# RMS inverse computed as a compact [128, 128] tile and spread to all partitions through DRAM, with the first feed-forward and short-conv rounds reordered around it

A Trainium2 kernel in raw Bass, reviewed for correctness before it was run.

## The reference

~~~python
import math
import jax, jax.numpy as jnp
from jax import lax
import numpy as np
D_MODEL = 1024
BATCH = 1
SEQ = 512
DEPTH = 2
CHUNK = 64
Q_BLOCK = 128
N_HEADS = 8
QK_NOPE_DIM = 128
QK_ROPE_DIM = 64
V_HEAD_DIM = 128
Q_LORA_RANK = 512
KV_LORA_RANK = 256
ROPE_THETA = 10000.0
MAX_POS_OFFSET = 16384
CONV_WIDTH = 3
D_FF = ((8 * D_MODEL // 3 + 255) // 256) * 256
RMS_EPS = 1e-6
N_MLA_LAYERS = (DEPTH + 1) // 2
N_CONV_LAYERS = DEPTH // 2
MLA_IN_DIM = Q_LORA_RANK + KV_LORA_RANK + QK_ROPE_DIM
kernel_name = "hybrid_mla_shortconv_swiglu_trunk"
def rms_norm(x, g):
    xf = x.astype(jnp.float32)
    y = xf * lax.rsqrt(jnp.mean(xf * xf, axis=-1, keepdims=True) + RMS_EPS)
    return (y * g.astype(jnp.float32)).astype(x.dtype)
def rope_tables(positions):
    inv_freq = 1.0 / (ROPE_THETA ** (jnp.arange(0, QK_ROPE_DIM, 2, dtype=jnp.float32) / QK_ROPE_DIM))
    ang = positions.astype(jnp.float32)[..., None] * inv_freq
    return jnp.cos(ang), jnp.sin(ang)
def apply_rope(x, cos, sin):
    xf = x.astype(jnp.float32)
    x1, x2 = jnp.split(xf, 2, axis=-1)
    out = jnp.concatenate([x1 * cos - x2 * sin, x1 * sin + x2 * cos], axis=-1)
    return out.astype(x.dtype)
def chunk_causal_mla_attention(q_n, q_r, k_n, k_r, v):
    bsz, seq, h, _ = q_n.shape
    nb = seq // Q_BLOCK
    scale = 1.0 / math.sqrt(QK_NOPE_DIM + QK_ROPE_DIM)
    qn_b = q_n.reshape(bsz, nb, Q_BLOCK, h, QK_NOPE_DIM).transpose(1, 0, 2, 3, 4)
    qr_b = q_r.reshape(bsz, nb, Q_BLOCK, h, QK_ROPE_DIM).transpose(1, 0, 2, 3, 4)
    k_chunk = jnp.arange(seq) // CHUNK
    def one_block(args):
        qn, qr, blk = args
        q_chunk = (blk * Q_BLOCK + jnp.arange(Q_BLOCK)) // CHUNK
        s = (jnp.einsum('bqhd,bkhd->bhqk', qn, k_n).astype(jnp.float32)
             + jnp.einsum('bqhd,bkd->bhqk', qr, k_r).astype(jnp.float32)) * scale
        mask = k_chunk[None, :] <= q_chunk[:, None]
        s = jnp.where(mask[None, None], s, jnp.float32(-1e30))
        p = jax.nn.softmax(s, axis=-1).astype(v.dtype)
        return jnp.einsum('bhqk,bkhd->bqhd', p, v)
    out = lax.map(one_block, (qn_b, qr_b, jnp.arange(nb)))
    return out.transpose(1, 0, 2, 3, 4).reshape(bsz, seq, h, V_HEAD_DIM)
def mla_mixer(h, positions, w_in, g_cq, g_ckv, w_uq, w_ukv, w_o):
    bsz, seq, _ = h.shape
    proj = h @ w_in
    c_q = proj[..., :Q_LORA_RANK]
    c_kv = proj[..., Q_LORA_RANK:Q_LORA_RANK + KV_LORA_RANK]
    k_r = proj[..., Q_LORA_RANK + KV_LORA_RANK:]
    c_q = rms_norm(c_q, g_cq)
    c_kv = rms_norm(c_kv, g_ckv)
    q = (c_q @ w_uq).reshape(bsz, seq, N_HEADS, QK_NOPE_DIM + QK_ROPE_DIM)
    q_n, q_r = q[..., :QK_NOPE_DIM], q[..., QK_NOPE_DIM:]
    kv = (c_kv @ w_ukv).reshape(bsz, seq, N_HEADS, QK_NOPE_DIM + V_HEAD_DIM)
    k_n, v = kv[..., :QK_NOPE_DIM], kv[..., QK_NOPE_DIM:]
    cos, sin = rope_tables(positions)
    q_r = apply_rope(q_r, cos[:, :, None, :], sin[:, :, None, :])
    k_r = apply_rope(k_r, cos, sin)
    attn = chunk_causal_mla_attention(q_n, q_r, k_n, k_r, v)
    return attn.reshape(bsz, seq, N_HEADS * V_HEAD_DIM) @ w_o
def short_conv_mixer(h, w_in, conv_w, w_out):
    bcx = h @ w_in
    b_gate = bcx[..., :D_MODEL]
    c_gate = bcx[..., D_MODEL:2 * D_MODEL]
    xp = bcx[..., 2 * D_MODEL:]
    u = c_gate * xp
    u_conv = lax.conv_general_dilated(
        u, conv_w[:, None, :].astype(u.dtype), window_strides=(1,),
        padding=[(CONV_WIDTH - 1, 0)], dimension_numbers=('NWC', 'WIO', 'NWC'),
        feature_group_count=D_MODEL)
    return (b_gate * u_conv) @ w_out
def swiglu(h, w_gate, w_up, w_down):
    return (jax.nn.silu(h @ w_gate) * (h @ w_up)) @ w_down
def setup_inputs(seed: int = 0) -> dict:
    key = jax.random.key(seed)
    ks = jax.random.split(key, 24)
    def w(k, shape, fan_in):
        return jax.random.normal(k, shape, jnp.float32) * (fan_in ** -0.5)
    def gain(k, shape):
        return 1.0 + 0.05 * jax.random.normal(k, shape, jnp.float32)
    x = jax.random.normal(ks[0], (BATCH, SEQ, D_MODEL), jnp.float32)
    offset = jax.random.randint(ks[1], (BATCH, 1), 0, MAX_POS_OFFSET, dtype=jnp.int32)
    positions = (offset + jnp.arange(SEQ, dtype=jnp.int32)[None, :]).astype(jnp.int32)
    L_a, L_b = N_MLA_LAYERS, N_CONV_LAYERS
    return {
        "x": x,
        "positions": positions,
        "mla_norm": gain(ks[2], (L_a, D_MODEL)),
        "mla_w_in": w(ks[3], (L_a, D_MODEL, MLA_IN_DIM), D_MODEL),
        "mla_g_cq": gain(ks[4], (L_a, Q_LORA_RANK)),
        "mla_g_ckv": gain(ks[5], (L_a, KV_LORA_RANK)),
        "mla_w_uq": w(ks[6], (L_a, Q_LORA_RANK, N_HEADS * (QK_NOPE_DIM + QK_ROPE_DIM)), Q_LORA_RANK),
        "mla_w_ukv": w(ks[7], (L_a, KV_LORA_RANK, N_HEADS * (QK_NOPE_DIM + V_HEAD_DIM)), KV_LORA_RANK),
        "mla_w_o": w(ks[8], (L_a, N_HEADS * V_HEAD_DIM, D_MODEL), N_HEADS * V_HEAD_DIM),
        "conv_norm": gain(ks[9], (L_b, D_MODEL)),
        "conv_w_in": w(ks[10], (L_b, D_MODEL, 3 * D_MODEL), D_MODEL),
        "conv_w": w(ks[11], (L_b, CONV_WIDTH, D_MODEL), CONV_WIDTH),
        "conv_w_out": w(ks[12], (L_b, D_MODEL, D_MODEL), D_MODEL),
        "ffn_norm": gain(ks[13], (DEPTH, D_MODEL)),
        "ffn_w_gate": w(ks[14], (DEPTH, D_MODEL, D_FF), D_MODEL),
        "ffn_w_up": w(ks[15], (DEPTH, D_MODEL, D_FF), D_MODEL),
        "ffn_w_down": w(ks[16], (DEPTH, D_FF, D_MODEL), D_FF),
        "final_norm": gain(ks[17], (D_MODEL,)),
    }
def reference(x, positions, mla_norm, mla_w_in, mla_g_cq, mla_g_ckv, mla_w_uq,
              mla_w_ukv, mla_w_o, conv_norm, conv_w_in, conv_w, conv_w_out,
              ffn_norm, ffn_w_gate, ffn_w_up, ffn_w_down, final_norm):
    h = x
    for i in range(DEPTH):
        j = i // 2
        if i % 2 == 0:
            h = h + mla_mixer(rms_norm(h, mla_norm[j]), positions, mla_w_in[j],
                              mla_g_cq[j], mla_g_ckv[j], mla_w_uq[j], mla_w_ukv[j], mla_w_o[j])
        else:
            h = h + short_conv_mixer(rms_norm(h, conv_norm[j]), conv_w_in[j],
                                     conv_w[j], conv_w_out[j])
        h = h + swiglu(rms_norm(h, ffn_norm[i]), ffn_w_gate[i], ffn_w_up[i], ffn_w_down[i])
    return rms_norm(h, final_norm)
_drawn_inputs = setup_inputs
def setup_inputs(seed=0):
    import zlib
    import numpy as np
    out = dict(_drawn_inputs(seed))
    spreads = {}
    factors = {'mla_norm': 3.256,
     'mla_g_cq': 5.611,
     'mla_g_ckv': 3.639,
     'ffn_norm': 3.196,
     'conv_norm': 4.398}
    for name, (base, spread) in spreads.items():
        noise = np.random.default_rng([zlib.crc32(name.encode()), seed]).standard_normal(out[name].shape)
        drawn = base * np.exp(spread * noise) if base else spread * noise
        out[name] = __import__('jax').numpy.asarray(drawn.astype(out[name].dtype))
    for name, factor in factors.items():
        out[name] = (out[name] * factor).astype(out[name].dtype)
    return out
~~~

## The kernel before

This version passed the check below.

Parts that the change does not touch are left out, as marked.

~~~python
from collections import Counter
from contextlib import ExitStack, contextmanager
import math
import numpy as np
import concourse.bass as bass
from concourse import mybir
F32 = mybir.dt.float32
F32R = mybir.dt.float32r
I32 = mybir.dt.int32
ALU = mybir.AluOpType
ACT = mybir.ActivationFunctionType
AX_X = mybir.AxisListType.X
ds = bass.ds
P = 128
SEQ = 512
TOK = SEQ // P
D = 1024
KD = D // P
HEADS, NOPE, ROPE, VDIM = 8, 128, 64, 128
QRANK, KVRANK = 512, 256
KQ, KKV = QRANK // P, KVRANK // P
D_FF = (8 * D // 3 + 255) // 256 * 256
KF = D_FF // P
CONV = 3
EPS = 1e-6
SCALE = 1.0 / math.sqrt(NOPE + ROPE)
HALF = ROPE // 2
SLOT = KD * 2 * P
PAIRS = HEADS // 2
UQ_N = KQ * 2 * (NOPE + ROPE)
UKV_N = KKV * 2 * (NOPE + VDIM)
LAST_K = [range(0, 8), range(8, 14), range(14, KF)]
PARTS_FIRST = [(0, 0), (0, 1), (1, 0), (1, 1), (0, 2), (2, 0), (1, 2), (2, 1), (2, 2)]
DOWN_ORDER = [PARTS_FIRST + [(3, 0), (3, 2), (3, 1)]] * 2
PART_N = [len(ks) * 2 * P for ks in LAST_K]
DOWN_SIZES = [[PART_N[i] for _, i in order] for order in DOWN_ORDER]
VEC_ROWS = [("mla_norm", KD), ("mla_g_cq", KQ), ("mla_g_ckv", KKV), ("ffn_norm0", KD), ("conv_norm", KD),
            ("ffn_norm1", KD), ("final_norm", KD), ("conv_w", CONV * KD)]
VEC = {}
for _name, _rows in VEC_ROWS:
    VEC[_name] = sum(r for _, r in VEC_ROWS[:len(VEC)])
N_VEC = sum(r for _, r in VEC_ROWS)
FREQ, SIGN, HALF_PI, HEAD_MASK = N_VEC, N_VEC + 1, N_VEC + 2, N_VEC + 3
N_COLS = N_VEC + 5
PT_STEP = 3 * P
QN, QR = 0, 2 * SEQ
KN = QR + SEQ
VV = KN + 2 * SEQ
PT = [VV + TOK * 2 * VDIM, VV + TOK * 2 * VDIM + TOK * PT_STEP + P]
MASK_K = PT[0]
MID_TILES = -(-(PT[1] + TOK * PT_STEP) // SEQ)
CKV = (HEADS - KKV) * SEQ
K_PAIRS = KD // 2
HT = SEQ // 2
BLOCK = K_PAIRS * P
X_B11, X_B12, X_B21, X_B22, X_T1, X_T2, X_T3, X_T4, X_FORMS = range(9)
X_PAIR = X_FORMS * HT
TILE_BYTES = SEQ * 4
PHASE = 256
PLACE = 32
SUMS_AT = [0, 6 * TILE_BYTES]
FORMS_AT = 12 * TILE_BYTES + PLACE
INNER_AT = FORMS_AT + 2 * K_PAIRS * X_PAIR * 4 + PHASE
INNER_HI_AT = PLACE
HELD = 5
MIXER_IN_AT = 2 * MID_TILES * TILE_BYTES + PLACE
MID_AT = [i * MID_TILES * TILE_BYTES + PLACE for i in range(2)]
TAIL_HI_AT, TAIL_LO_AT = ([FORMS_AT + n * TILE_BYTES for n in at] for at in ((10, 14, 2, 6), (12, 8, 4, 0)))
MIX_AT = INNER_AT + 2 * KD * TILE_BYTES
CONV_AT = HEAD_OUT_AT = (INNER_AT, INNER_AT + KD * TILE_BYTES)
SIN_AT, SQ_AT, *SECOND_AT, SOFTMAX_AT = (INNER_AT + (2 * KD + i) * TILE_BYTES for i in range(5))
ARENA = INNER_AT + KF * TILE_BYTES
INNER_TAIL_AT = [FORMS_AT + n * TILE_BYTES for n in (10, 18)]
DOWN_SUMS_AT = [FORMS_AT - PLACE + PHASE + n * TILE_BYTES for n in (26, 29)]
PI_BELOW = 3.1415925
ROUND = 1.5 * 2.0 ** 23
FIRST_K = ((0, 1), (1, 2), (2, 3), (3, 5), (5, KD))
FIRST_N = 3 * P
FIRST_PIECES = [(int(k0 >= 5), (k0 - 5 * (k0 >= 5)) * FIRST_N, (k1 - 5 * (k0 >= 5)) * FIRST_N) for k0, k1 in FIRST_K]
X_BY_ACT = 2
WARM_UP = 13
MASKED = -float(2.0 ** 93)
Q_BANKS, K_BANKS, V_BANKS, TURNED, HEAD_BANKS = (4, 5, 6), (1, 2), (4, 5), ((7, 0, 1, 3), (7, 0, 6, 0)), (3, 7)
LATENT_BANKS, KEY_BANK, CQ_BANKS = (4, 5), 6, (1, 2, 0, 3)
W_O_BANKS, DOWN_BANKS, CONV_OUT_BANKS = ((4, 5), (2, 6)), ((4, 5), (6, 7)), ((4, 5), (6, 7))
GATE_BANK, UP_BANK = 4, 0
LEFT_BANKS, HALF_BANKS = (4, 5, 7, 6), (7, 5)
ROUND_USES = dict(b0=5, b1=4, b2=3, b3=4, b4=2, b5=2, b6=2, b7=3)
PROB = [[h * 1280 + x for x in (0, 128, 384, 768)] for h in range(2)]
# ... lines 90 to 122 left out
def build(nc, x, head_in, positions, weights_in, out):
    with ExitStack() as ctx:
        def sb(name, cols, dt=F32):
            return ctx.enter_context(nc.sbuf_tensor(name, [P, cols], dt))
        def sem(name):
            return ctx.enter_context(nc.semaphore(name))
# ... lines 129 to 134 left out
        assert (nc.sbuf_base - arena_at) % PHASE == 0
        def placed(name, at, cols, dt=F32R):
            return nc.alloc_sbuf_tensor_at(name, [P, cols], dt, offset=arena_at + at)
        a_hi, a_lo = (placed(n, MIXER_IN_AT + i * KD * TILE_BYTES, KD * SEQ) for i, n in enumerate(("a_hi", "a_lo")))
# ... lines 139 to 151 left out
        inner_tail_hi = placed("inner_tail_hi", INNER_TAIL_AT[0], KD * SEQ)
        inner_tail, inner_tail_lo = placed("inner_tail", INNER_TAIL_AT[1], KD * SEQ, F32), placed("inner_tail_lo", INNER_TAIL_AT[1], KD * SEQ)
        DOWN_SUMS = tuple(placed(n, at, 3 * BLOCK) for n, at in zip(("down_s_hi", "down_s_lo"), DOWN_SUMS_AT))
        second = [placed(f"second{h}", SECOND_AT[h], SEQ) for h in range(2)]
        sin, sq = placed("sin", SIN_AT, SEQ, F32), placed("sq", SQ_AT, SEQ, F32)
        raw = [sb(f"raw{s}", SLOT) for s in range(2)]
        split_slots = [sb(f"split{s}", 2 * SLOT + (PHASE, PLACE)[s] // 4, F32R) for s in range(2)]
        block_hi, block_lo = ([t[:, i * SLOT:(i + 1) * SLOT] for t in split_slots] for i in range(2))
        w_hi, w_lo = ([t[:, PLACE // 4 + i * SLOT:PLACE // 4 + (i + 1) * SLOT] for t in split_slots] for i in range(2))
        work = sb("work", 6 * SEQ)
        cos = sb("cos", SEQ)
        rstd = sb("rstd", SEQ)
        acc = sb("acc", SEQ)
        ident, ones_r = sb("ident", P), sb("ones", P, F32R)
        ones = ones_r[:, :].bitcast(F32)
        acc_hi, acc_lo = (placed(n, SUMS_AT[1] + (4 + i) * TILE_BYTES, SEQ) for i, n in enumerate(("acc_hi", "acc_lo")))
        row_max, exp_bias, row_sum, row_inv = (placed(n, SOFTMAX_AT + 32 * i, 8, F32)
                                               for i, n in enumerate(("row_max", "exp_bias", "row_sum", "row_inv")))
        (token_rms, token_sum, x_scale, x_scale2, latent_sum, latent_rms, latent_scale, query_sum, query_scale) = (
            numbers[:, k * TOK:(k + 1) * TOK] for k in range(9))
        eps, act_scratch = numbers[:, 9 * TOK:9 * TOK + 1], numbers[:, 9 * TOK + 1:9 * TOK + 2]
        bank = [ctx.enter_context(nc.psum_tensor(f"bank{b}", [P, SEQ], F32)) for b in range(8)]
        A, MID, HEAD_OUT = (a_hi, a_lo), (mid_hi, mid_lo), (oo_hi, oo_lo)
        CONV_IN, INNER, X = (u_hi, u_lo), (inner_hi, inner_lo), (x_hi, x_lo)
        TAIL_FORMS = list(zip(tail_hi, tail_lo))
        LATENT = tuple(t[:, CKV:CKV + KKV * SEQ] for t in HEAD_OUT)
# ... lines 178 to 204 left out
        SWAPPED = ((slice(0, ROPE), slice(ROPE, P)), (slice(ROPE, P), slice(0, ROPE)))
        OWN, OTHER = ([[slice(half + g * HALF, half + (g + 1) * HALF) for half in (0, ROPE)] for g in order] for order in ((0, 1), (1, 0)))
# ... lines 207 to 228 left out
        taps_started = sem("taps_started")
        query_squares_added = sem("query_squares_added")
        squares_added = sem("squares_added")
        acc_high, acc_split = sem("acc_high"), sem("acc_split")
        stat_summed = sem("stat_summed")
        key_rotated = sem("key_rotated")
        key_rest, key_ready = sem("key_rest"), sem("key_ready")
        rotated = sem("rotated")
        token_scales = sem("token_scales")
        tile_summed = sem("tile_summed")
        rms_spread = sem("rms_spread")
        rms_done = sem("rms_done")
        silu_done = sem("silu_done")
        angles_ready, trig_done = sem("angles_ready"), sem("trig_done")
        masks_cleared, query_mask, key_mask = sem("masks_cleared"), sem("query_mask"), sem("key_mask")
        key_masked, second_ready = sem("key_masked"), sem("second_ready")
        ones_made, ident_made = sem("ones_made"), sem("ident_made")
        keys_done = sem("keys_done")
        rope_ready = sem("rope_ready")
        scores_done = sem("scores_done")
        max_ready = sem("max_ready")
        rotary_done = sem("rotary_done")
        first_query_done = sem("first_query_done")
        inverse_ready = sem("inverse_ready")
        probs_ready = sem("probs_ready")
# ... lines 254 to 276 left out
        def _(sp):
            T = Tally()
            def load(s, c, n=SLOT, unused=False):
                k = T.add(f"slot{s}")
                if not unused:
                    wait(sp, w_split[s], k - 1)
                sp.dma_start(raw[s][:, 0:n].rearrange("p (o n) -> p o n", o=1),
                             weights_in[ds(c, 1), :, 0:n].rearrange("o p n -> p o n")).then_inc(raw_loaded[s], 16)
            def loads(c0, rounds, sizes):
                per = len(sizes)
                with T.loop(sp, rounds, slot0=per // 2, slot1=per // 2) as i:
                    for k, n in enumerate(sizes):
                        load(k % 2, i * per + (c0 + k), n)
                return c0 + rounds * per
            def load_piece(i):
                sl, c0, c1 = FIRST_PIECES[i]
                sp.dma_start(loaded_piece(i), weights_in[sl, :, c0:c1]).then_inc(piece_loaded[i], 16)
            def load_tokens(j):
                sp.dma_start(x_tokens[j], x[j * P:(j + 1) * P, :]).then_inc(tokens_loaded[j], 16)
            for i in range(len(FIRST_K)):
                load_piece(i)
                if i >= X_BY_ACT:
                    sp.dma_start(head[:, x_columns(i)], head_in[:, x_columns(i)]).then_inc(x_loaded[i], 16)
            T.add("slot0")
            T.add("slot1")
            load(0, 2, unused=True)
            for j in range(TOK - 1):
                load_tokens(j)
            load(1, 3, unused=True)
            sp.wait_ge(tokens_squared, 1)
            load_tokens(TOK - 1)
            for c, n in [(4, UQ_N), (5, UKV_N)]:
                load(c % 2, c, n)
            c = loads(6, PAIRS - 1, [UQ_N, UKV_N])
            c = loads(c, 2, [SLOT] * 2)
            for layer in range(2):
                c = loads(c, KF // 2, [SLOT] * 2)
                for k, n in enumerate(DOWN_SIZES[layer]):
                    load(k % 2, c + k, n)
                c += len(DOWN_SIZES[layer])
                if layer == 0:
                    c = loads(c, 8, [SLOT] * 2)
            for j in range(TOK - 1):
                sp.wait_ge(left_ready, j + 1)
                sp.wait_ge(right_ready, j + 1)
                sp.dma_start(out[j * P:(j + 1) * P, :], xT[:, j * D:(j + 1) * D]).then_inc(out_stored, 16)
            sp.wait_ge(left_ready, TOK)
            sp.dma_start(out[(TOK - 1) * P:, 0:SEQ], y_half(TOK - 1, 0)).then_inc(out_stored, 16)
            sp.wait_ge(out_stored, 16 * (TOK + 1))
        @block.gpsimd
        def _(pool):
            pool.wait_ge(piece_hi, 4)
            pool.dma_start(sin[:, :].bitcast(I32), positions.partition_broadcast(P)).then_inc(positions_loaded, 16)
            n = [0]
# ... lines 331 to 348 left out
            for to, of in SWAPPED:
                do(pool.tensor_tensor(part[to, :], key[of, :], sin[of, :], ALU.mult))
            pool.tensor_tensor(turned_key, turned_key, part, ALU.add).then_inc(key_rotated, 1)
            for m in range(2, KQ):
                add_query_squares(m)
# ... lines 354 to 356 left out
            for h in range(2):
                for rows in OWN[h]:
                    pool.tensor_copy(second[h][rows, :], tile(work, 5)[rows, :]).then_inc(second_ready, 1)
                    seconds[0] += 1
                    pool.wait_ge(second_ready, seconds[0])
            pool.wait_ge(key_mask, 2)
            for h in range(2):
                pool.wait_ge(key_ready, h + 1)
                rows = OTHER[h][0]
                pool.tensor_copy(tile(a_lo, KQ + KKV + h)[rows, :], mid_lo[rows, MASK_K:MASK_K + SEQ]).then_inc(key_masked, 1)
                pool.wait_ge(key_masked, h + 1)
            def split(s, n=SLOT):
                pool.wait_ge(hi_split[s], T.add(f"slot{s}") - 1)
                pool.tensor_tensor(w_lo[s][:, 0:n], raw[s][:, 0:n], w_hi[s][:, 0:n], ALU.subtract).then_inc(w_split[s], 1)
            T = Tally()
# ... lines 372 to 381 left out
        def _(pe):
            T = Tally()
# ... lines 384 to 404 left out
            def k_tiles(s, banks, buf, ks, first, last, ready=None, n0=0):
# ... lines 406 to 413 left out
                return mm
            def stat(b, tiles):
                T.add("added", tiles)
                pe.wait_ge(acc_split, T.add("acc"))
                open_bank(b)
                pe.matmul(bank[b][:, :], ones_r[:, :], acc_hi[:, :], start=True, stop=False, skip_group_check=True)
                pe.matmul(bank[b][:, :], ones_r[:, :], acc_lo[:, :], start=False, stop=True, skip_group_check=True).then_inc(stat_summed, 1)
            def token_stat(b, squares):
                open_bank(b)
                for j in range(TOK):
                    mm = pe.matmul(bank[b][:, j:j + 1], squares[:, j * P:(j + 1) * P], ones[:, 0:1], start=True, stop=True)
                mm.then_inc(stat_summed, 1)
            def spread(b, diagonals):
                open_bank(b)
# ... lines 428 to 503 left out
            def scores():
# ... lines 505 to 507 left out
                for h in range(2):
                    pe.wait_ge(drained[Q_BANKS[h]], queries[h])
                    pe.wait_ge(drained[K_BANKS[h]], keys[h])
                    for qi in range(TOK):
                        L = (qi + 1) * P
# ... lines 513 to 671 left out
            def ffn(made, last=False):
# ... lines 673 to 690 left out
                last_tiles(1, plain1, LAST_K[1])
                pe.wait_ge(operand_ready, made + KF)
                pe.wait_ge(inner_split, T.add("inner_forms", K_PAIRS))
                winograd(0, 0, inner_block, DOWN_SUMS)
# ... lines 695 to 732 left out
            def token_sums(h):
                pe.wait_ge(half_squared, h + 1)
                for j in range(2 * h, 2 * h + 2):
                    for squares, first in ((acc, True), (tile(work, 5), False)):
                        mm = pe.matmul(bank[6][:, j:j + 1], squares[:, j * P:(j + 1) * P], ones[:, 0:1], start=first, stop=not first,
                                       skip_group_check=True)
                mm.then_inc(stat_summed, 1)
            def turn_right(h):
                for j in range(2 * h, 2 * h + 2):
# ... lines 742 to 764 left out
            turn_left(2)
            turn_left(3)
        @block.scalar
        def _(act):
            T = Tally()
            def split(s, n=SLOT):
                k = T.add(f"slot{s}")
                act.wait_ge(raw_loaded[s], (k - 1) * 16)
                act.wait_ge(chunk_done[s], k - 1)
                act.activation(w_hi[s][:, 0:n], raw[s][:, 0:n], ACT.Copy).then_inc(hi_split[s], 1)
            def rms(b, width):
                act.wait_ge(stat_summed, T.add("stat"))
                act.activation(bank[b][:, :], bank[b][:, :], ACT.Sqrt, bias=eps[:, 0:1], scale=1.0 / width).then_inc(rms_done, 1)
            def token_rms_of(b, width):
                act.wait_ge(stat_summed, T.add("stat"))
                act.activation(token_rms[:, :], bank[b][:, 0:TOK], ACT.Sqrt, bias=eps[:, 0:1], scale=1.0 / width).then_inc(drained[b], 1)
            def take(dst, src, scale=1.0):
                act.activation(dst, src, ACT.Copy, scale=scale).then_inc(hi_taken, 1)
            def square(src, dst, ring):
                if ring:
                    wait(act, squares_added, max(0, T.add("added") - ring))
                act.activation(dst, src, ACT.Square).then_inc(squared, 1)
            def acc_high_part():
                act.wait_ge(squares_added, T.now("added"))
                act.activation(acc_hi[:, :], acc[:, :], ACT.Copy).then_inc(acc_high, 1)
# ... lines 790 to 822 left out
            act.wait_ge(tokens_squared, TOK)
            act.activation(token_rms[:, :], token_sum[:, :], ACT.Sqrt, bias=eps[:, 0:1], scale=1.0 / D).then_inc(rms_done, 1)
            act.wait_ge(drained[7], T.add("b7"))
            act.activation(latent_rms[:, :], latent_sum[:, :], ACT.Sqrt, bias=eps[:, 0:1], scale=1.0 / KVRANK).then_inc(rms_done, 1)
            split(1)
            act.wait_ge(rms_spread, 1)
            act.activation(sq[:, :], bank[7][:, :], ACT.Copy).then_inc(drained[7], 1)
            act.wait_ge(rms_spread, 2)
            act.activation(rstd[:, :], bank[0][:, :], ACT.Copy).then_inc(drained[0], 1)
            act.wait_ge(angles_ready, 1)
            act.activation(sin[:, :], cos[:, :], ACT.Sin, scale=vec[:, SIGN:SIGN + 1]).then_inc(trig_done, 1)
            act.activation(cos[:, :], cos[:, :], ACT.Abs).then_inc(trig_done, 1)
            act.wait_ge(trig_done, 2)
            act.activation(cos[:, :], cos[:, :], ACT.Sin, bias=vec[:, HALF_PI:HALF_PI + 1], scale=-1.0).then_inc(trig_done, 1)
            idle_sqrt()
            for t, b in enumerate(LATENT_BANKS):
# ... lines 839 to 874 left out
            def exps(h):
                for qi in range(TOK):
                    act.wait_ge(max_ready, T.add("max"))
                    k, L = h * TOK + qi, (qi + 1) * P
                    act.activation(work[:, PROB[h][qi]:PROB[h][qi] + L], bank[qi][:, 0:L], ACT.Exp, bias=exp_bias[:, k:k + 1],
                                   scale=query_scale[:, qi:qi + 1], accum_out=row_sum[:, k:k + 1]).then_inc(drained[qi], 1)
            def normalised(h):
                for qi in range(TOK):
                    act.wait_ge(inverse_ready, T.add("inverse"))
                    k, pr = h * TOK + qi, work[:, PROB[h][qi]:PROB[h][qi] + (qi + 1) * P]
                    act.activation(pr, pr, ACT.Copy, scale=row_inv[:, k:k + 1]).then_inc(probs_ready, 1)
            def turned(h, tiles):
                for qi in tiles:
# ... lines 888 to 893 left out
            def second_queries():
                for h in range(2):
                    for rows in OWN[h]:
                        act.activation(second[h][rows, :], tile(work, 5)[rows, :], ACT.Copy).then_inc(second_ready, 1)
            query_of(0, 0)
            rotary_queries()
            query_of(0, 1)
            act.wait_ge(key_rest, 1)
            for h in range(2):
                act.activation(tile(a_lo, KQ + KKV + h), tile(work, 2), ACT.Copy,
                               scale=vec[:, HEAD_MASK + h:HEAD_MASK + h + 1]).then_inc(key_ready, 1)
            keys()
            split(0, UQ_N)
            act.wait_ge(drained[7], T.add("b7"))
            act.activation(token_rms[:, :], query_sum[:, :], ACT.Sqrt, bias=eps[:, 0:1], scale=1.0 / QRANK).then_inc(rms_done, 1)
            T.add("stat", 2)
            act.activation(act_scratch[:, :], eps[:, :], ACT.Exp)
# ... lines 911 to 948 left out
            def x_operands(k, banks, norm, split_next):
# ... lines 950 to 957 left out
                for h, b in enumerate(banks):
                    act.wait_ge(drained[b], T.add(f"b{b}"))
                    act.activation(tile(buf, h), tile(xT, 2 * k + h), ACT.Copy, scale=gain(norm, 2 * k + h)).then_inc(x_scaled, 1)
                act.wait_ge(x_scaled, T.add("scaled", 2))
                part_hi(0)
# ... lines 963 to 970 left out
            def silu(m):
                act.wait_ge(gate_scaled, T.add("gated"))
                act.activation(tile(work, 3 + m), tile(work, 3 + m), ACT.Silu).then_inc(silu_done, 1)
            def blocks_hi(s):
                k = T.add(f"slot{s}")
                act.wait_ge(formed[s], T.add(f"formed{s}"))
                act.wait_ge(chunk_done[s], k - 1)
                act.activation(block_hi[s][:, :], raw[s][:, :], ACT.Copy).then_inc(hi_split[s], 1)
            def sums_hi_of(s, dst=None):
                act.activation((dst or s_hi[s])[:, :], sums, ACT.Copy).then_inc(sums_hi[s], 1)
            def copy(g, n):
                b = (GATE_BANK, UP_BANK)[g] + (n == 5)
                act.wait_ge(product_done[n], T.add(f"p{n}"))
                act.activation(copies[g][(1, 5, 6).index(n)], bank[b][:, 0:HT], ACT.Copy).then_inc(product_copied, 1)
            def copy_last(g, s):
                b = (GATE_BANK, UP_BANK)[g]
                act.wait_ge(drained[b + 2], T.add(f"b{b + 2}"))
# ... lines 988 to 990 left out
            def inner_his(ms, ready):
                for m in ms:
                    if m > 1:
                        act.wait_ge(inner_ready, ready + m - 1)
                    take(tile(inner_hi, m), tile(inner, m))
            def gate(copy_first=False):
                if copy_first:
                    copy(0, 1)
# ... lines 999 to 1006 left out
                copy_last(0, 0)
            def up(copy_first=False):
                if copy_first:
                    copy(1, 1)
# ... lines 1011 to 1035 left out
            def down(layer):
                split(0)
                split(1, PART_N[1])
                for k in range(K_PAIRS):
                    cols = slice(k * 2 * SEQ, (k + 1) * 2 * SEQ)
                    act.wait_ge(inner_formed, layer * K_PAIRS + k + 1)
                    act.activation(inner_tail_hi[:, cols], inner_tail[:, cols], ACT.Copy).then_inc(inner_tail_high, 1)
                block_forms_hi(0)
                split(1)
# ... lines 1045 to 1077 left out
                pair_squares(3)
                acc_high_part()
                split(1)
                conv_scaled(3)
                conv_tail_hi(3)
                banks_used(dict(b0=3, b1=3, b2=3, b3=3, b4=2, b5=2, b6=2, b7=2))
            def ffn(layer):
                acc_high_part()
                idle_sqrt()
                rms(4, D)
                blocks_hi(0)
                sums_hi_of(0)
                act.wait_ge(drained[1], T.add("b1"))
                for m in range(2):
                    act.activation(tile(work, 3 + m), tile(work, 3 + m), ACT.Silu).then_inc(silu_done, 1)
                banks_used(dict(b0=1, b2=1, b3=1, b4=1))
                rest = KF // 2 - 1
                gate(copy_first=True)
                up(copy_first=True)
                gate()
                up(copy_first=True)
                with T.loop(act, rest - 3, slot0=1, slot1=1, formed0=1, formed1=1, p1=2, p5=2, p6=2, gated=2, b0=1, b2=1, b4=1, b6=1):
                    gate()
                    up()
                gate()
                split(0)
                copy(1, 1)
                copy(1, 5)
                silu(0)
                silu(1)
                ready = layer * (KF - 2)
                inner_his(range(2), ready)
                copy(1, 6)
                inner_his(range(2, HELD), ready)
                copy_last(1, 1)
                inner_his(range(HELD, 12), ready)
                split(1, PART_N[1])
                inner_his(range(12, KF), ready)
                banks_used({f"b{b}": rest for g in (GATE_BANK, UP_BANK) for b in (g + 1, g + 3)})
                down(layer)
            mixer_out(W_O_BANKS, "ffn_norm0")
            ffn(0)
            idle_sqrt()
            T.add("x", K_PAIRS)
            act.wait_ge(stat_summed, T.add("stat"))
            act.activation(rstd[:, :], bank[6][:, :], ACT.Sqrt, bias=eps[:, 0:1], scale=1.0 / D).then_inc(drained[6], 1)
            banks_used(dict(b6=1))
            def taps(m):
                for b in range(2):
                    act.wait_ge(u_made, m + b + 1)
                    act.activation(mix_y[b], mix_u[b], ACT.Copy, scale=tap(CONV - 1, m + b)).then_inc(taps_started, 1)
            def mixed_hi(m):
                for b in range(2):
                    act.wait_ge(mix_made, m + b + 1)
                    take(tile(u_hi, m + b), mix_b[b])
            blocks_hi(0)
            sums_hi_of(0)
            split(1)
# ... lines 1136 to 1171 left out
            def half_rms(h):
                act.wait_ge(stat_summed, T.add("stat"))
                act.activation(token_rms[:, 2 * h:2 * h + 2], bank[6][:, 2 * h:2 * h + 2], ACT.Sqrt, bias=eps[:, 0:1],
                               scale=1.0 / D).then_inc(drained[6], 1)
            def right(j):
                act.wait_ge(token_scaled, j // 2 + 1)
                act.wait_ge(right_turned, j + 1)
                act.activation(y_half(j, 1), bank[j][:, :], ACT.Copy, scale=query_scale[:, j:j + 1]).then_inc(right_ready, 1)
            half_square(0)
            half_rms(0)
# ... lines 1182 to 1190 left out
        def _(v):
            T = Tally()
            def do(instruction):
                instruction.then_inc(step, 1)
                T.add("step")
            def settle():
                v.wait_ge(step, T.now("step"))
            def drain(b, instruction):
                instruction.then_inc(drained[b], 1)
                T.add(f"b{b}")
# ... lines 1201 to 1203 left out
            def all_ready():
                v.wait_ge(operand_ready, T.now("operand"))
            def landed(*banks):
                for b in banks:
                    v.wait_ge(drained[b], T.now(f"b{b}"))
            def done(s, before=0):
                v.wait_ge(chunk_done[s], T.now(f"slot{s}") - before)
            def split(s, n=SLOT):
                v.wait_ge(hi_split[s], T.add(f"slot{s}") - 1)
                v.tensor_tensor(w_lo[s][:, 0:n], raw[s][:, 0:n], w_hi[s][:, 0:n], ALU.subtract).then_inc(w_split[s], 1)
# ... lines 1214 to 1224 left out
                do(v.memset(acc[:, :], 0.0))
                settle()
            def acc_rest():
                v.wait_ge(acc_high, T.add("acc"))
                v.tensor_tensor(acc_lo[:, :], acc[:, :], acc_hi[:, :], ALU.subtract).then_inc(acc_split, 1)
            def add_squares(buffers):
                for buf in buffers:
                    wait(v, squares_added, T.now("added"))
                    v.wait_ge(squared, T.add("squared"))
                    T.add("added")
                    v.tensor_tensor(acc[:, :], acc[:, :], buf, ALU.add).then_inc(squares_added, 1)
            def inverse_rms(b):
                v.wait_ge(rms_done, T.add("rms"))
                drain(b, v.reciprocal(rstd[:, :], bank[b][:, :]))
                landed(b)
            def scaled(m, b):
                drain(b, v.tensor_tensor(tile(work, m), bank[b][:, :], rstd[:, :], ALU.mult))
            def taken():
                v.wait_ge(hi_taken, T.add("taken"))
            def lo(dst, src, hi):
                return v.tensor_tensor(dst, src, hi, ALU.subtract)
            def rotate(dst, tmp, src, b=None):
                do(v.tensor_tensor(dst, src, cos[:, :], ALU.mult))
                for to, of in SWAPPED:
                    part = v.tensor_tensor(tmp[to, :], src[of, :], sin[of, :], ALU.mult)
                    if to.start and b is not None:
                        drain(b, part)
# ... lines 1252 to 1256 left out
                T.add("rotated")
            def diagonals(dst, scale):
                for j in range(TOK):
                    v.tensor_scalar(dst[:, j * P:(j + 1) * P], ident[:, :], scale[:, j:j + 1], None, ALU.mult).then_inc(token_scales, 1)
            def small(instruction):
                do(instruction)
# ... lines 1263 to 1298 left out
            less_turns(2048.0)
            v.wait_ge(rms_done, T.add("rms"))
            small(v.reciprocal(x_scale[:, :], token_rms[:, :]))
            small(v.tensor_tensor(x_scale2[:, :], x_scale[:, :], x_scale[:, :], ALU.mult))
            v.wait_ge(stat_summed, 1)
            drain(7, v.tensor_tensor(latent_sum[:, :], bank[7][:, 0:TOK], x_scale2[:, :], ALU.mult))
            v.wait_ge(rms_done, T.add("rms"))
            small(v.reciprocal(latent_scale[:, :], latent_rms[:, :]))
            small(v.tensor_tensor(latent_scale[:, :], latent_scale[:, :], x_scale[:, :], ALU.mult))
# ... lines 1308 to 1407 left out
            rotary_rest()
            v.wait_ge(stat_summed, 2)
            drain(7, v.tensor_tensor(query_sum[:, :], bank[7][:, 0:TOK], x_scale2[:, :], ALU.mult))
            keys()
            v.wait_ge(rms_done, T.add("rms"))
            small(v.reciprocal(query_scale[:, :], token_rms[:, :]))
            small(v.scalar_tensor_tensor(query_scale[:, :], query_scale[:, :], SCALE, x_scale[:, :], ALU.mult, ALU.mult))
# ... lines 1415 to 1478 left out
            def x_rest_of(k, n):
                half = X_PAIR // 2
                cols, own = slice(k * X_PAIR + n * half, k * X_PAIR + (n + 1) * half), slice(n * half, (n + 1) * half)
                v.wait_ge(x_hi_made, T.add("x"))
                v.tensor_tensor(x_lo[:, cols], x_form[k % 2][:, own], x_hi[:, cols], ALU.subtract).then_inc(x_split, 1)
            def mixer_out(all_banks, scale=None):
                for c in range(K_PAIRS):
                    banks = all_banks[c % 2]
# ... lines 1487 to 1502 left out
            def forms(s):
# ... lines 1504 to 1512 left out
                settle()
                v.tensor_tensor(s4, a12, s2, ALU.subtract).then_inc(formed[s], 1)
            def forms_split(s, sums_of=None):
                v.wait_ge(hi_split[s], T.add(f"slot{s}") - 1)
                v.tensor_tensor(block_lo[s][:, :], raw[s][:, :], block_hi[s][:, :], ALU.subtract).then_inc(w_split[s], 1)
                hi, rest = sums_of or (s_hi[s], s_lo[s])
                v.wait_ge(sums_hi[s], T.add(f"sums{s}"))
                v.tensor_tensor(rest[:, :], sums, hi[:, :], ALU.subtract).then_inc(sums_split[s], 1)
            def plain_round():
                forms(0)
                done(0)
                inverse_rms(4)
                scaled(3, 0)
                scaled(4, 1)
                forms_split(0)
                forms(1)
                done(1)
                for b in range(2):
                    v.wait_ge(silu_done, T.add("silu"))
                    drain(2 + b, v.tensor_tensor(tile(inner, b), bank[2 + b][:, :], tile(work, 3 + b), ALU.mult))
                landed(2, 3)
            def gate_times_rms(m, banks):
                landed(*banks)
                t = tile(work, 3 + m)
                v.tensor_tensor(t, t, rstd[:, :], ALU.mult).then_inc(gate_scaled, 1)
            def top_left(g, dst):
                v.wait_ge(product_copied, T.add("copied"))
# ... lines 1540 to 1608 left out
            def inner_tail_rest(k):
                cols = slice(k * 2 * SEQ, (k + 1) * 2 * SEQ)
                v.wait_ge(inner_tail_high, T.add("inner_tail"))
                v.tensor_tensor(inner_tail_lo[:, cols], inner_tail[:, cols], inner_tail_hi[:, cols], ALU.subtract).then_inc(inner_split, 1)
            def down_corners(s):
                v.wait_ge(product_copied, T.add("copied"))
# ... lines 1615 to 1755 left out
            def conv_mix(m):
# ... lines 1757 to 1766 left out
                v.wait_ge(mix_made, m + 2)
            def drained_part(tiles, b0, scale):
                for b in range(2):
                    drain(b0 + b, v.tensor_tensor(tiles[b], bank[b0 + b][:, :], scale, ALU.mult))
# ... lines 1771 to 1776 left out
                v.wait_ge(drained[b], T.add(f"b{b}"))
                do(v.tensor_tensor(b_half(1, 1), copies[1][0], copies[1][1], ALU.add))
                drain(b + 3, v.tensor_tensor(b_half(1, 0), bank[b + 3][:, 0:HT], copies[1][0], ALU.add))
                settle()
                landed(b + 1, b + 2, b + 3)
            def next_forms(s):
                for n in range(2):
                    wait(v, sums_split[n], T.now(f"sums{n}"))
                forms(s)
            forms(0)
            conv_tail_rest(3)
            done(0)
            forms_split(0)
            v.wait_ge(drained[6], T.add("b6"))
            do(v.reciprocal(rstd[:, :], rstd[:, :]))
            settle()
            do(v.tensor_tensor(rstd2, rstd[:, :], rstd[:, :], ALU.mult))
            settle()
            drained_part(mix_y, 2, rstd2)
            done(1)
            for b in range(2):
                drain(b, v.tensor_copy(mix_b[b], bank[b][:, :]))
            landed(0, 1)
            split(1)
            next_forms(0)
            top_left(0, u_half)
            top_right(0, u_half)
            corners(0)
# ... lines 1805 to 1845 left out
            def token_scale(h):
                v.wait_ge(drained[6], T.add("b6"))
                v.reciprocal(query_scale[:, 2 * h:2 * h + 2], token_rms[:, 2 * h:2 * h + 2]).then_inc(token_scaled, 1)
            def left(j):
                v.wait_ge(token_scaled, j // 2 + 1)
# ... lines 1851 to 1861 left out
            left(3)
def columns(w, cols):
    return w.reshape(-1, P, w.shape[1])[:, :, cols].transpose(1, 0, 2).reshape(P, -1)
def block_order(chunk):
# ... lines 1866 to 1901 left out
def kernel(**inputs):
# ... lines 1903 to 1912 left out
    constants = np.stack([np.tile(freq, P // HALF), np.repeat([1, -1], P // 2), np.full(P, math.pi / 2),
                          np.tile(np.repeat([1, 0], HALF), 2), np.tile(np.repeat([0, 1], HALF), 2)])
# ... lines 1915 to 1923 left out
    args = {n: nc.dram_tensor(n, a.shape, mybir.dt.from_np(a.dtype), kind="ExternalInput").ap() for n, a in arrays.items()}
    out = nc.dram_tensor("out", (SEQ, D), F32, kind="ExternalOutput").ap()
# ... lines 1926 to 1929 left out
~~~

## The change

The ones-matmul leaves the same 512 sums on every partition, so square root and reciprocal were repeated 128 times over. The new version lets each 32-partition quadrant handle one 128-token slice, so VectorE processes 128 columns instead of 512. SP then stores the inverted tile to DRAM and reads rows 0, 32, 64 and 96 back, broadcast into `rstd`. VectorE and ScalarE work is reordered to cover the round trip, and the Silu table is loaded early.

~~~diff
--- before.py
+++ after.py
@@ -160,8 +160,10 @@
         w_hi, w_lo = ([t[:, PLACE // 4 + i * SLOT:PLACE // 4 + (i + 1) * SLOT] for t in split_slots] for i in range(2))
         work = sb("work", 6 * SEQ)
         cos = sb("cos", SEQ)
         rstd = sb("rstd", SEQ)
+        rms_part = sb("rms_part", P)
+        rms_rows = nc.dram_tensor("rms_rows", (P, P), F32).ap()
         acc = sb("acc", SEQ)
         ident, ones_r = sb("ident", P), sb("ones", P, F32R)
         ones = ones_r[:, :].bitcast(F32)
         acc_hi, acc_lo = (placed(n, SUMS_AT[1] + (4 + i) * TILE_BYTES, SEQ) for i, n in enumerate(("acc_hi", "acc_lo")))
@@ -237,8 +239,9 @@
         token_scales = sem("token_scales")
         tile_summed = sem("tile_summed")
         rms_spread = sem("rms_spread")
         rms_done = sem("rms_done")
+        rms_inverted, inverse_stored, rstd_landed = sem("rms_inverted"), sem("inverse_stored"), sem("rstd_landed")
         silu_done = sem("silu_done")
         angles_ready, trig_done = sem("angles_ready"), sem("trig_done")
         masks_cleared, query_mask, key_mask = sem("masks_cleared"), sem("query_mask"), sem("key_mask")
         key_masked, second_ready = sem("key_masked"), sem("second_ready")
@@ -287,8 +290,15 @@
                 with T.loop(sp, rounds, slot0=per // 2, slot1=per // 2) as i:
                     for k, n in enumerate(sizes):
                         load(k % 2, i * per + (c0 + k), n)
                 return c0 + rounds * per
+            def spread_inverse():
+                n = T.add("inverse")
+                sp.wait_ge(rms_inverted, n)
+                sp.dma_start(rms_rows, rms_part[:, :]).then_inc(inverse_stored, 16)
+                sp.wait_ge(inverse_stored, 16 * n)
+                rows = rms_rows.rearrange("(q r) n -> q r n", q=TOK)[:, 0, :]
+                sp.dma_start(rstd[:, :].rearrange("p (q n) -> p q n", q=TOK), rows.partition_broadcast(P)).then_inc(rstd_landed, 16)
             def load_piece(i):
                 sl, c0, c1 = FIRST_PIECES[i]
                 sp.dma_start(loaded_piece(i), weights_in[sl, :, c0:c1]).then_inc(piece_loaded[i], 16)
             def load_tokens(j):
@@ -309,14 +319,18 @@
                 load(c % 2, c, n)
             c = loads(6, PAIRS - 1, [UQ_N, UKV_N])
             c = loads(c, 2, [SLOT] * 2)
             for layer in range(2):
-                c = loads(c, KF // 2, [SLOT] * 2)
+                c = loads(c, 2, [SLOT] * 2)
+                spread_inverse()
+                c = loads(c, KF // 2 - 2, [SLOT] * 2)
                 for k, n in enumerate(DOWN_SIZES[layer]):
                     load(k % 2, c + k, n)
                 c += len(DOWN_SIZES[layer])
                 if layer == 0:
-                    c = loads(c, 8, [SLOT] * 2)
+                    c = loads(c, 2, [SLOT] * 2)
+                    spread_inverse()
+                    c = loads(c, 6, [SLOT] * 2)
             for j in range(TOK - 1):
                 sp.wait_ge(left_ready, j + 1)
                 sp.wait_ge(right_ready, j + 1)
                 sp.dma_start(out[j * P:(j + 1) * P, :], xT[:, j * D:(j + 1) * D]).then_inc(out_stored, 16)
@@ -773,9 +787,12 @@
                 act.wait_ge(chunk_done[s], k - 1)
                 act.activation(w_hi[s][:, 0:n], raw[s][:, 0:n], ACT.Copy).then_inc(hi_split[s], 1)
             def rms(b, width):
                 act.wait_ge(stat_summed, T.add("stat"))
-                act.activation(bank[b][:, :], bank[b][:, :], ACT.Sqrt, bias=eps[:, 0:1], scale=1.0 / width).then_inc(rms_done, 1)
+                for q in range(TOK):
+                    rows, cols = slice(q * P // TOK, (q + 1) * P // TOK), slice(q * P, (q + 1) * P)
+                    part = act.activation(rms_part[rows, :], bank[b][rows, cols], ACT.Sqrt, bias=eps[rows, 0:1], scale=1.0 / width)
+                part.then_inc(drained[b], 1)
             def token_rms_of(b, width):
                 act.wait_ge(stat_summed, T.add("stat"))
                 act.activation(token_rms[:, :], bank[b][:, 0:TOK], ACT.Sqrt, bias=eps[:, 0:1], scale=1.0 / width).then_inc(drained[b], 1)
             def take(dst, src, scale=1.0):
@@ -1086,14 +1103,20 @@
                 idle_sqrt()
                 rms(4, D)
                 blocks_hi(0)
                 sums_hi_of(0)
+                act.activation(act_scratch[:, :], eps[:, :], ACT.Silu)
                 act.wait_ge(drained[1], T.add("b1"))
                 for m in range(2):
                     act.activation(tile(work, 3 + m), tile(work, 3 + m), ACT.Silu).then_inc(silu_done, 1)
                 banks_used(dict(b0=1, b2=1, b3=1, b4=1))
                 rest = KF // 2 - 1
-                gate(copy_first=True)
+                copy(0, 1)
+                blocks_hi(1)
+                copy(0, 5)
+                sums_hi_of(1)
+                copy(0, 6)
+                copy_last(0, 0)
                 up(copy_first=True)
                 gate()
                 up(copy_first=True)
                 with T.loop(act, rest - 3, slot0=1, slot1=1, formed0=1, formed1=1, p1=2, p5=2, p6=2, gated=2, b0=1, b2=1, b4=1, b6=1):
@@ -1118,10 +1141,9 @@
             mixer_out(W_O_BANKS, "ffn_norm0")
             ffn(0)
             idle_sqrt()
             T.add("x", K_PAIRS)
-            act.wait_ge(stat_summed, T.add("stat"))
-            act.activation(rstd[:, :], bank[6][:, :], ACT.Sqrt, bias=eps[:, 0:1], scale=1.0 / D).then_inc(drained[6], 1)
+            rms(6, D)
             banks_used(dict(b6=1))
             def taps(m):
                 for b in range(2):
                     act.wait_ge(u_made, m + b + 1)
@@ -1233,11 +1255,12 @@
                     v.wait_ge(squared, T.add("squared"))
                     T.add("added")
                     v.tensor_tensor(acc[:, :], acc[:, :], buf, ALU.add).then_inc(squares_added, 1)
             def inverse_rms(b):
-                v.wait_ge(rms_done, T.add("rms"))
-                drain(b, v.reciprocal(rstd[:, :], bank[b][:, :]))
-                landed(b)
+                v.wait_ge(drained[b], T.add(f"b{b}"))
+                v.reciprocal(rms_part[:, :], rms_part[:, :]).then_inc(rms_inverted, 1)
+            def inverse_spread():
+                v.wait_ge(rstd_landed, 16 * T.add("inverse"))
             def scaled(m, b):
                 drain(b, v.tensor_tensor(tile(work, m), bank[b][:, :], rstd[:, :], ALU.mult))
             def taken():
                 v.wait_ge(hi_taken, T.add("taken"))
@@ -1521,11 +1544,12 @@
             def plain_round():
                 forms(0)
                 done(0)
                 inverse_rms(4)
+                forms_split(0)
+                inverse_spread()
                 scaled(3, 0)
                 scaled(4, 1)
-                forms_split(0)
                 forms(1)
                 done(1)
                 for b in range(2):
                     v.wait_ge(silu_done, T.add("silu"))
@@ -1785,12 +1809,11 @@
                 forms(s)
             forms(0)
             conv_tail_rest(3)
             done(0)
+            inverse_rms(6)
             forms_split(0)
-            v.wait_ge(drained[6], T.add("b6"))
-            do(v.reciprocal(rstd[:, :], rstd[:, :]))
-            settle()
+            inverse_spread()
             do(v.tensor_tensor(rstd2, rstd[:, :], rstd[:, :], ALU.mult))
             settle()
             drained_part(mix_y, 2, rstd2)
             done(1)
~~~

## The check

The check is the build for the chip, then a run in the instruction-level simulator with its race detector on. The run must end, and the outputs must be finite and agree with the reference within bounds. The ways it can end:

A. it passes
B. a data race: two accesses to the same memory (SBUF, PSUM or DRAM) that nothing orders, a PSUM bank conflict among them
C. a semaphore race: a wait that different increments can meet, or an increment or clear that is not ordered with a wait and can change what the wait sees
D. deadlock or hang: instructions wait on each other for ever, whether the build finds the cycle, the simulator stops, or the run times out
E. NaN or inf turns up in an output or on the way
F. wrong values: finite, but they differ from the reference by more than the check allows
G. a read of memory that was never written or still holds another tile's data, or an access out of bounds
H. the build refuses the kernel: no space, an operand or instruction that the hardware rules do not allow, or a check of the builder such as low-precision accumulation
I. the chip stops the program with an error

## The review, before the run

**Deadlock through SP's in-order stream.** This is the main risk. `spread_inverse()` sits behind four loads of the phase, and load k of a slot waits `w_split[s] >= k-1`.
- Feed-forward: the third load needs the split of the first. The fourth needs the split of the second.
- `plain_round` contains no split of those two chunks. Its `done(0)` and `done(1)` wait for PE to finish them, so both were split earlier. VectorE's `forms_split(0)` belongs to the third load.
- Short conv: `done(0)` guards banks 2 and 3, and `done(1)` guards banks 0 and 1. These are the first two chunks, already split. The later `split(1)` belongs to the fourth load.
- The fifth load needs `forms_split(0)`, which comes before `inverse_spread()` and needs only ScalarE's `blocks_hi(0)` and `sums_hi_of(0)`. No cycle.

**Counts.**
- SP calls `spread_inverse` three times: layer 0, conv, layer 1. VectorE pairs `inverse_rms` with `inverse_spread` three times in that order. The waits are 1, 2, 3 on `rms_inverted` and 16, 32, 48 on the two DMA semaphores, with one transfer in flight on each.
- The loops still cover 2+9 = 11 and 2+6 = 8 rounds.
- `drained[4]` still gets one increment per statistic, now from ScalarE. VectorE counts it with `T.add(f"b{b}")`, and ScalarE still uses `banks_used(... b4=1)`. Bank 6 is unchanged.
- `rms_done` loses both the increment and the wait.
- ScalarE's "inverse" tally, used by `normalised`, belongs to another engine's `Tally`.

**rms_part.** Four activations write disjoint quadrants, and only the last one signals. The Trainium skill's "PSUM — Partial Sum Buffer" page calls the ScalarE queue strict FIFO, so the last completion covers the first three. VectorE inverts in place after `drained[b]`, and SP reads after `rms_inverted`. The next write follows `rstd_landed`, VectorE's later work and PE's next statistic.

**rms_rows.** It is fully written before it is read: `sp.wait_ge(inverse_stored, 16 * n)` separates the two DMAs. The next store waits for a VectorE inversion that follows the previous landing.

**rstd.** Earlier readers feed the residual whose squares make the next statistic, so they finish before the inversion. `scaled` and `rstd2` follow `inverse_spread()`.

**PSUM.** ScalarE only reads the bank, and PE reopens it after `drained`. VectorE no longer touches it, so no collision.

**First gate round.** `copy(0, 5)` precedes `sums_hi_of(1)`. Product 5 needs only slot 0 and already drained banks, so delaying VectorE's slot 1 split cannot block it. `blocks_hi(1)` still waits for `formed[1]`. `sums` stays intact because `forms` waits for `sums_split`. The tallied operations appear to match those of `gate`, though its middle is omitted.

**Shapes and values.** `[:, 0, :]` picks rows 0, 32, 64 and 96. Row 32q holds tokens 128q to 128q+127. The broadcast source [128, 4, 128] matches the rearranged `rstd`. All statistic rows are equal, so the result is the same inverse as before. Operand start partitions are 0, 32, 64 and 96, with `eps` sliced alike. Every byte of `rms_part` is written.

**Space.** `rms_part` adds 512 bytes per partition, a multiple of `PHASE`, after the phased allocations. The visible sizes, with `xT` assumed separate, come to about 216 KiB before the change. The reserved scratch is not shown, so the margin is not fully closed.

**act_scratch.** `idle_sqrt` presumably writes it too, and the Silu warm-up then writes it on the same engine with no wait between. Nothing reads the value.

**Least trust:** the single signal for four activations, together with the unsynchronised scratch rewrite, if the detector ignores same-engine order. The SBUF margin and `partition_broadcast` on a two-dimensional access pattern come next.

A 80%, B 6%, C 2%, D 4%, E 1%, F 1%, G 1%, H 4%, I 1%

Forecast: A.

## The result

The version failed with a data race.

~~~text
RaceCondition: Single-core race (core 0)
WRITE(numbers) without proper synchronization with prior op WRITE(numbers) which is Activation instruction #227, but this WRITE is only synchronized with Activation instructions through #226.
Prior Instruction I-5079 : ACT Activation out=[dt.float32@numbers_set+37:[[40, 128], [1, 1]]] in=[dt.float32@numbers_set+36:[[40, 128], [1, 1]], 0, 1, 0] func=ActivationFunctionType.Sqrt 
Current Instruction I-5089 : ACT Activation out=[dt.float32@numbers_set+37:[[40, 128], [1, 1]]] in=[dt.float32@numbers_set+36:[[40, 128], [1, 1]], 0, 1, 0] func=ActivationFunctionType.Silu 
~~~

## The repair

A later version passed the same check. Against the failing version:

~~~diff
--- before.py
+++ after.py
@@ -166,18 +166,19 @@
         acc = sb("acc", SEQ)
         ident, ones_r = sb("ident", P), sb("ones", P, F32R)
         ones = ones_r[:, :].bitcast(F32)
         acc_hi, acc_lo = (placed(n, SUMS_AT[1] + (4 + i) * TILE_BYTES, SEQ) for i, n in enumerate(("acc_hi", "acc_lo")))
         row_max, exp_bias, row_sum, row_inv = (placed(n, SOFTMAX_AT + 32 * i, 8, F32)
                                                for i, n in enumerate(("row_max", "exp_bias", "row_sum", "row_inv")))
         (token_rms, token_sum, x_scale, x_scale2, latent_sum, latent_rms, latent_scale, query_sum, query_scale) = (
             numbers[:, k * TOK:(k + 1) * TOK] for k in range(9))
         eps, act_scratch = numbers[:, 9 * TOK:9 * TOK + 1], numbers[:, 9 * TOK + 1:9 * TOK + 2]
+        silu_scratch = numbers[:, 9 * TOK + 2:9 * TOK + 3]
         bank = [ctx.enter_context(nc.psum_tensor(f"bank{b}", [P, SEQ], F32)) for b in range(8)]
         A, MID, HEAD_OUT = (a_hi, a_lo), (mid_hi, mid_lo), (oo_hi, oo_lo)
         CONV_IN, INNER, X = (u_hi, u_lo), (inner_hi, inner_lo), (x_hi, x_lo)
         TAIL_FORMS = list(zip(tail_hi, tail_lo))
         LATENT = tuple(t[:, CKV:CKV + KKV * SEQ] for t in HEAD_OUT)
         def tile(t, m, n=SEQ):
             return t[:, m * SEQ:m * SEQ + n]
         first_raw = placed("first_raw", MID_AT[0], KD * FIRST_N, F32)
         x_tokens = [work[:, j % 3 * D:(j % 3 + 1) * D] for j in range(TOK)]
@@ -1098,19 +1099,19 @@
                 conv_scaled(3)
                 conv_tail_hi(3)
                 banks_used(dict(b0=3, b1=3, b2=3, b3=3, b4=2, b5=2, b6=2, b7=2))
             def ffn(layer):
                 acc_high_part()
                 idle_sqrt()
                 rms(4, D)
                 blocks_hi(0)
                 sums_hi_of(0)
-                act.activation(act_scratch[:, :], eps[:, :], ACT.Silu)
+                act.activation(silu_scratch[:, :], eps[:, :], ACT.Silu)
                 act.wait_ge(drained[1], T.add("b1"))
                 for m in range(2):
                     act.activation(tile(work, 3 + m), tile(work, 3 + m), ACT.Silu).then_inc(silu_done, 1)
                 banks_used(dict(b0=1, b2=1, b3=1, b4=1))
                 rest = KF // 2 - 1
                 copy(0, 1)
                 blocks_hi(1)
                 copy(0, 5)
                 sums_hi_of(1)
~~~

## Which parts matter

Each of these was run through the same check:

- only the part of the repair at lines 175 to 175 (from `bank = [ctx.enter_context(nc.psum_tensor(f"bank{b}", [P, SEQ], F32)) f`) of the failing version: failed with a data race, as before

## Why

The cause is one line added to `ffn`: `act.activation(act_scratch[:, :], eps[:, :], ACT.Silu)`. It writes a column that an earlier ScalarE instruction has just written, and no wait orders the two writes.

The column can be identified from the message. `TOK` is 4, so `eps` is column 36 of `numbers` and `act_scratch` is column 37. Both instructions in the message read `numbers_set+36` and write `numbers_set+37`. The earlier one is a `Sqrt`. The body of `idle_sqrt` is left out, but `idle_sqrt()` is the call that fits. The `Sqrt` activations in `rms` write `rms_part` in this version, not `numbers`.

The printed code order in `ffn` is:

1. `acc_high_part()`, whose activation increments `acc_high`.
2. `idle_sqrt()`.
3. `rms(4, D)`: one wait on `stat_summed`, then four activations, the last of which increments `drained[4]`.
4. `blocks_hi(0)`: waits on `formed[0]` and `chunk_done[0]`, then one activation.
5. `sums_hi_of(0)`: one activation.
6. The new Silu.

The instruction names agree with this. From the `Sqrt` I-5079, one wait, four activations, two waits and two activations lead to I-5089, which is the Silu.

The figures #226 and #227 follow from the waits. `stat_summed` comes from PE after `acc_split`. VectorE signals `acc_split` only after `acc_high`. So the wait in `rms` proves that the activation in `acc_high_part` has completed, which fits #226. The idle `Sqrt`, #227, comes next and its completion has not been passed back to ScalarE. The two waits in `blocks_hi(0)` do not help: `formed[0]` is signalled by `forms(0)`, which VectorE runs before `inverse_rms(4)`, the first printed place where it waits for this statistic's increment of `drained[4]`. PE's side of `chunk_done[0]` is mostly left out, but the message shows that this wait does not cover #227 either. At the Silu, ScalarE is therefore known to be complete only through #226. The detector does not accept ScalarE's program order as an ordering of these two writes.

The repair names a new column, `silu_scratch = numbers[:, 9 * TOK + 2:9 * TOK + 3]`, which is column 38. The access patterns show a row of 40, so it is in bounds. The warm-up is pointed at that column. With no shared bytes there is no conflict between the pair, so the repair removes the overlap and does not merely hide it.

The definition alone was run and failed with a data race, as before. The line that uses the new column is therefore needed. That line without the definition would name nothing; not run. Column 38 is written once in each of the two `ffn` calls, and the passing run shows that those two writes are accepted.

A smaller alternative is to move the Silu below `act.wait_ge(drained[1], T.add("b1"))`. VectorE's `scaled(4, 1)` drains bank 1 after its wait on `drained[4]`, so that wait appears to cover #227. The table load would then no longer overlap the DRAM round trip. Not run.

The rest of the change needed no repair: the DRAM spread, the three `spread_inverse()` calls, the four quadrant activations with a single increment, and the reordered gate round all stand unchanged in the passing version. The message does not say which layer's `ffn` raised it.

## On a chip

Probably no harm on a chip: both instructions write a four-byte scratch value per partition that no printed line reads, so either order of landing gives the same outputs. This rests on the printed code, and no chip run is shown. A related hazard is real, since the Trainium skill's "VectorE: DVE Perf Modes" page reports stale same-engine reads when no semaphore intervenes, but here no read depends on the write.

## The review in hindsight

The review found the exact place and still forecast A, with B at 6%. It wrote that the Silu warm-up "writes it on the same engine with no wait between. Nothing reads the value." The second sentence answers whether outputs can go wrong, but the check also runs a race detector, and two unordered writes are enough for that.

It then left open "if the detector ignores same-engine order". The printed kernel gives evidence on that point. ScalarE increments `trig_done` itself and then executes `act.wait_ge(trig_done, 2)` before it rewrites `cos`. It also waits on its own `x_scaled`, and VectorE calls `settle()` between dependent instructions. A kernel that relied on engine order would not need these.

The review drew on the strict FIFO queue to trust the single signal for four activations. That was sound, because VectorE waits on the last one's increment, and the passing version keeps it. Putting that signal and the scratch rewrite together as one doubt hid the difference: one has a completion wait and the other has none. Tracing the waits between `idle_sqrt()` and the Silu, namely `stat_summed`, `formed[0]` and `chunk_done[0]`, would have shown none that is known to follow the idle `Sqrt`.

## What to carry to other kernels

Under this race detector, two ScalarE writes to the same bytes need a wait that covers the first or an explicit drain between them, even when the value is never read. When a dummy activation is added to load a table early, list every other writer of its scratch bytes and find the semaphore chain that proves the previous one complete. A wait covers instructions only up to the one whose increment feeds it, so an unsignalled instruction just after that is still open. Giving the dummy write its own column removed the conflict here.
